# A change to a kernel

A Trainium2 kernel in raw Bass. Each change is traced through the code before it is run; then its result is given, and at the end why.

## The inputs

From the reference program:

~~~python
D_MODEL = 1024
BATCH = 1
SEQ = 256
DEPTH = 1
NORM_EPS = 1e-6
L2_EPS = 1e-6
ROPE_THETA = 500000.0
NEG_INF = -1e30
GDN_HEADS = 8
GDN_DK = 128
GDN_DV = 128
GDN_CONV = 4
GDN_CHUNK = 64
NSA_HEADS = 8
NSA_GROUPS = 2
NSA_REP = NSA_HEADS // NSA_GROUPS
NSA_DK = 128
NSA_DV = 128
ROT_DIM = NSA_DK // 4
CMP_LEN = 32
CMP_STRIDE = 16
SEL_LEN = 64
SEL_TOPK = 16
WINDOW = 512
Q_BLOCK = 128
SEL_FORCE = 1e4
MEM_LEN = 256
XATTN_HEADS = 4
XATTN_DH = 128
N_EXPERTS = 32
TOP_K = 4
D_EXPERT = D_MODEL
SWIGLU_LIMIT = 7.0
SWIGLU_ALPHA = 1.702
MOE_BLOCK = 256
IN_WIDTHS = (
    GDN_HEADS * GDN_DK,
    GDN_HEADS * GDN_DK,
    GDN_HEADS * GDN_DV,
    GDN_HEADS * GDN_DV,
    GDN_HEADS,
    GDN_HEADS,
    NSA_HEADS * NSA_DK,
    NSA_GROUPS * NSA_DK,
    NSA_GROUPS * NSA_DV,
    NSA_GROUPS * NSA_DK,
    NSA_GROUPS * NSA_DV,
    NSA_GROUPS * NSA_DK,
    NSA_GROUPS * NSA_DV,
    NSA_HEADS * 3,
    D_MODEL,
    D_MODEL,
)
D_IN = sum(IN_WIDTHS)
~~~

The reference program's inputs, by name, type and shape:

~~~text
x: float32 [1, 256, 1024]
mem: float32 [1, 256, 1024]
attn_norm_g: float32 [1, 1024]
w_in: float32 [1, 1024, 8744]
gdn_conv_w: float32 [1, 4, 3072]
gdn_a_log: float32 [1, 8]
gdn_dt_bias: float32 [1, 8]
gdn_norm_g: float32 [1, 128]
cmp_pe_k: float32 [1, 32, 128]
cmp_w1_k: float32 [1, 4096, 128]
cmp_w2_k: float32 [1, 128, 128]
cmp_pe_v: float32 [1, 32, 128]
cmp_w1_v: float32 [1, 4096, 128]
cmp_w2_v: float32 [1, 128, 128]
w_branch_a: float32 [1, 1024, 1024]
w_branch_b: float32 [1, 1024, 1024]
w_mix_out: float32 [1, 1024, 1024]
xattn_norm_g: float32 [1, 1024]
mem_norm_g: float32 [1, 1024]
xattn_w_q: float32 [1, 1024, 512]
xattn_w_kv: float32 [1, 1024, 1024]
xattn_w_o: float32 [1, 512, 1024]
ffn_norm_g: float32 [1, 1024]
router_w: float32 [1, 1024, 32]
router_b: float32 [1, 32]
w_gate_up: float32 [1, 32, 1024, 2048]
b_gate_up: float32 [1, 32, 2048]
w_down: float32 [1, 32, 1024, 1024]
b_down: float32 [1, 32, 1024]
final_norm_g: float32 [1024]
~~~

## The kernel

This version passes the check below. Parts that the changes do not touch are left out, as marked.

~~~python
import math
import numpy as np
import concourse.bass as bass
from concourse import mybir
from contextlib import ExitStack
P = 128
D = 1024
KT = D // P
SEQ = 256
TT = SEQ // P
HEADS = 8
GROUPS = 2
REP = HEADS // GROUPS
DH = 128
CONV = 4
ROT = 32
CMP_LEN, CMP_STRIDE = 32, 16
NCMP = (SEQ - CMP_LEN) // CMP_STRIDE + 1
XH = 4
NE = 32
TOPK = 4
CAP = 64
# ... lines 23 to 28 stand in the diff
C_NQ = C_B + 2 * HEADS
C_KC = C_NQ + D
KV = GROUPS * DH
C_VC, C_KS, C_VS, C_KW, C_VW = (C_KC + KV * i for i in range(1, 6))
# ... lines 33 to 40 stand in the diff
K_EPS = K_SEL + NE
NK = K_EPS + 1
R_ROT, R_COS, R_SIN = 0, ROT, ROT + SEQ
NR = ROT + 2 * SEQ
SLOT = 256
RING = 4
def constants():
    c = np.zeros((P, NK), np.float32)
    j, i = np.meshgrid(np.arange(P), np.arange(P), indexing="ij")
    c[:, K_ID:K_ID + P] = j == i
    c[:, K_TRIU:K_TRIU + P] = j <= i
    c[:, K_STRICT:K_STRICT + P] = j < i
# ... lines 53 to 61 stand in the diff
        c[:, K_CMPA + t * NCMP:K_CMPA + (t + 1) * NCMP] = np.where(ok, 0, NEG)
        c[:, K_CMPM + t * NCMP:K_CMPM + (t + 1) * NCMP] = ok
    c[:, K_E:K_E + NE] = np.arange(NE)
    c[:, K_SEL:K_SEL + NE] = np.arange(P)[:, None] % NE == np.arange(NE)
    c[:, K_EPS] = EPS
    r = np.zeros((ROT, NR), np.float32)
    half = ROT // 2
    for m in range(half):
        r[m + half, R_ROT + m] = -1
        r[m, R_ROT + m + half] = 1
    freq = np.exp(np.float32(-math.log(500000.0)) * np.arange(half, dtype=np.float32) * np.float32(2.0 / ROT))
# ... lines 73 to 79 stand in the diff
    def cols(w, c0, k=KT, n=SLOT):
        return w[:, c0:c0 + n].rearrange("(k p) n -> p k n", p=P)
    w_in = a["w_in"]
# ... lines 83 to 86 left out
    N_LOOP = len(chunks)
    N_MB = len(chunks)
    chunks += [cols(w_in, C_MB + c) for c in range(0, D, SLOT)]
    N_VS = len(chunks)
# ... lines 91 to 107 left out
    N_END = len(chunks)
    ctx = ExitStack()
    with ctx:
        def sb(name, shape, dt=f32):
            return ctx.enter_context(nc.sbuf_tensor(name, shape, dt))
        def sem(name):
            return ctx.enter_context(nc.semaphore(name))
        EXPERT = KT * 2 * D + KT * D
        early = sb("early", [P, EXPERT])
        at = {"early": 0, "mid": 0}
        def part(region, name, *dims, rows=P):
# ... lines 119 to 127 left out
        def E(*dims, rows=P):
            return part(early, "early", *dims, rows=rows)
        X = sb("X", [P, TT, D])
        hT = sb("hT", [P, KT, SEQ])
        C = sb("C", [P, NK])
        R = sb("R", [ROT, NR])
        ring = sb("ring", [P, RING, KT * SLOT])
        big = sb("big", [P, 32, SEQ])
        mb = sb("mb", [P, KT, SEQ])
        xkT = sb("xkT", [P, XH, SEQ])
# ... lines 138 to 150 stand in the diff
        OA = EXPERT - HEADS * SEQ
        rowsA, rowsB, memx, Xn = E(P), E(P), E(TT, D), E(TT, D)
        mT = E(KT, SEQ)
        cT = E(3 * HEADS, SEQ)
        assert at["early"] == CT_END
        raw = E(2, 2, SEQ + CONV - 1)
        cy, csg = E(2, 2 * SEQ), E(2, 2 * SEQ)
        GB = E(2, SEQ, rows=HEADS)
# ... lines 159 to 175 stand in the diff
        oaT = E(HEADS, SEQ)
# ... lines 177 to 183 left out
        S = [E(REP, SEQ) for _ in range(2)]
# ... lines 185 to 202 left out
        names = """c_in rope_in rows_in x_in mem_in wba_in ab_in w2_in rt_in gbrow_in bias_in fg_in out_out
# ... lines 204 to 211 stand in the diff
        lg_mm lg_sub lg_exp lg_ok rk_mm pass_ok prep_ok
# ... lines 213 to 215 left out
        ring_in = [sem(f"ring_in{i}") for i in range(RING)]
        gu_in = [sem(f"gu_in{k}") for k in range(KT)]
# ... lines 218 to 223 stand in the diff
        one = C[:, K_ONES:K_ONES + 1]
        def gain(n):
            return colsA[:, CONV * 24 + 8 * n:CONV * 24 + 8 * n + 8]
        def rw(slot):
            return ring[:, slot, :].rearrange("p (k n) -> p k n", k=KT)
# ... lines 229 to 239 left out
        bselb = M(CAP)
# ... lines 241 to 250 stand in the diff
        at["rt"] = 0
# ... lines 252 to 261 left out
        wg = early[:, 0:KT * 2 * D].rearrange("p (k n) -> p k n", k=KT)
        wd = early[:, KT * 2 * D:EXPERT].rearrange("p (k n) -> p k n", k=KT)
# ... lines 264 to 273 left out
        @block.sync
# ... lines 275 to 315 stand in the diff
                    sp.dma_start(wg[:, k, :], a["w_gate_up"][bass.ds(e, 1), k * P:(k + 1) * P, :].rearrange("o p n -> (o p) n")).then_inc(gu_in[k], 16)
                for k in range(KT):
                    sp.wait_ge(s["dn_used"], n * KT + (k + 1 - KT))
                    sp.dma_start(wd[:, k, :], a["w_down"][bass.ds(e, 1), k * P:(k + 1) * P, :].rearrange("o p n -> (o p) n")).then_inc(dn_in[k], 16)
# ... lines 320 to 336 left out
        def _(pe):
            def mm(out, lhsT, rhs, start=True, stop=True):
                return pe.matmul(out, lhsT, rhs, start=start, stop=stop)
            def tr(out, in_):
                n = in_.shape[0]
                return pe.transpose(out, in_, C[0:n, K_ID:K_ID + n])
            def norm_T(n):
                src = x3n if n == 3 else Xn if n < 2 else x2n
# ... lines 345 to 364 left out
            def chunk(slot, nth, turn, src, tok=False, tiles=2, half=None, kt=KT):
                bank = PB[slot % 2]
                if half in (None, 0):
                    pe.wait_ge(ring_in[slot], nth)
                    pe.wait_ge(s["proj_taken"], turn)
                w = rw(slot) if kt == KT else ring[:, slot, 0:kt * SLOT].rearrange("p (k n) -> p k n", k=kt)
                for i in range(2):
                    if half is not None and i != half:
                        continue
                    for k in range(kt):
                        if tok:
                            last = mm(bank[:, i * SLOT:(i + 1) * SLOT], src[:, k, i * P:(i + 1) * P], w[:, k, :], k == 0, k == kt - 1)
                        else:
                            last = mm(bank[:, i * SEQ:(i + 1) * SEQ], w[:, k, i * P:(i + 1) * P], src[:, k, :], k == 0, k == kt - 1)
                if half in (None, 1):
                    last.then_inc(s["proj_done"], 1)
# ... lines 381 to 388 left out
            for q in range(4):
# ... lines 390 to 462 stand in the diff
                chunk_n(n, hT, tok=True)
            for n in range(N_XKV, N_W1):
                chunk_n(n, mT, tok=n >= N_XKV + 2)
            for v in range(2):
                for l in range(CMP_LEN):
                    n = N_W1 + 2 * v + l // 16
                    if l % 16 == 0:
                        pe.wait_ge(ring_in[n % RING], 16 * (n // RING + 1))
                        if l == 0:
                            pe.wait_ge(s["proj_taken"], n + 1)
# ... lines 473 to 484 left out
            for r in range(6):
                if r >= 2:
                    pe.wait_ge(s["rope_ok"], r - 1)
                src = big[0:ROT, 8 + 2 * r:10 + 2 * r, :] if r < 4 else big[0:ROT, 20 + 2 * (r - 4):22 + 2 * (r - 4), :]
# ... lines 489 to 648 left out
        def _(act):
            def fn(out, in_, f=ACT.Copy, **kw):
                return act.activation(out, in_, f, **kw)
            def norm(n, src, junk):
# ... lines 653 to 667 stand in the diff
            act.drain()
            fn(g1[:, 3, :], g1[:, 2, :], ACT.Ln, bias=one[0:HEADS, :]).then_inc(s["sp_exp"], 1)
            act.wait_ge(s["gc_ok"], 1)
            fn(TP[:, 2, :], g1[:, 0, :], ACT.Exp)
# ... lines 672 to 679 stand in the diff
                    act.wait_ge(s["conv_ok"], 4 * it + (j + 1))
# ... lines 681 to 722 stand in the diff
                fn(mb[:, i:i + 2, :].rearrange("p a b -> p (a b)"), PB[n % 2], ACT.Sigmoid).then_inc(s["proj_taken"], 1)
            fn(big[:, 24:32, :], big[:, 24:32, :], ACT.Sigmoid)
            fn(zs, big[:, 0:8, :], ACT.Sigmoid).then_inc(s["zsig"], 1)
            for n in range(N_VS, N_XKV):
                act.wait_ge(s["proj_done"], n + 1)
                fn(vtok[:, n - N_VS, :, :].rearrange("p a b -> p (a b)"), PB[n % 2]).then_inc(s["proj_taken"], 1)
            for n in range(N_XKV, N_W1):
                act.wait_ge(s["proj_done"], n + 1)
                i = n - N_XKV
                if i < 2:
                    fn(xkT[:, 2 * i:2 * i + 2, :].rearrange("p a b -> p (a b)"), PB[n % 2]).then_inc(s["proj_taken"], 1)
                else:
                    fn(xv[:, :, (i - 2) * SLOT:(i - 1) * SLOT], PB[n % 2].rearrange("p (a b) -> p a b", b=SLOT)).then_inc(s["proj_taken"], 1)
# ... lines 736 to 741 stand in the diff
            act.wait_ge(s["cs_max"], 1)
            fn(sc, sc, ACT.Exp).then_inc(s["cs_exp"], 1)
# ... lines 744 to 787 left out
            act.wait_ge(s["proj_taken"], N_END + 2)
            norm(3, X, x3n)
            act.wait_ge(s["lg_sub"], 1)
            fn(gate, lw, ACT.Exp).then_inc(s["lg_exp"], 1)
            def experts(t):
                act.wait_ge(s["pgt_mm"], t + 1)
                fn(PGT.rearrange("p a b c -> p (a b c)"), PB[2]).then_inc(s["pgt_ok"], 1)
                for e in range(2):
                    act.wait_ge(s["act_g"], 2 * t + (e + 1))
                    fn(sg, gg, ACT.Sigmoid, scale=ALPHA).then_inc(s["act_s"], 1)
                    act.wait_ge(s["ht_mm"], 2 * t + (e + 1))
# ... lines 799 to 804 stand in the diff
            many = act.value_load(npass[0:1, 0:1], min_val=0, max_val=SEQ)
# ... lines 806 to 811 left out
        def _(dve):
            dr = dve.drain
            def tt(out, a0, a1, op):
                return dve.tensor_tensor(out, a0, a1, op)
            def ts(out, a0, s1, op, s2=None, op2=None):
                return dve.tensor_scalar(out, a0, s1, s2, op) if op2 is None else dve.tensor_scalar(out, a0, s1, s2, op, op2)
            def stt(out, a0, sc_, a1, op, op2):
                return dve.scalar_tensor_tensor(out, a0, sc_, a1, op, op2)
            def bc(v, n):
# ... lines 821 to 828 stand in the diff
                    last = ts(dst[:, t, :], src[:, t, :], stat[:, n, 2, t:t + 1], ALU.mult)
# ... lines 830 to 876 left out
            scale_rows(1, memx, Xn)
# ... lines 878 to 926 stand in the diff
                    win = big[:, 16 + 2 * v + g, :].rearrange("p (m b) -> p b m", b=CMP_STRIDE)
# ... lines 928 to 935 left out
            stt(flat2(oaT), flat2(oaT), colsB[:, 2 * CMP_LEN:2 * CMP_LEN + 1], flat2(zs), ALU.mult, ALU.mult).then_inc(s["z_ok"], 1)
# ... lines 937 to 942 left out
            for r in range(6):
                i = 8 + 2 * r if r < 4 else 20 + 2 * (r - 4)
                src = big[0:ROT, i:i + 2, :]
# ... lines 946 to 958 left out
            r1, r2 = small[:, 32:48], small[:, 48:64]
# ... lines 960 to 976 left out
            def maxima(i):
# ... lines 978 to 983 left out
                src = psum[:, o:o + REP * w].rearrange("p (a b) -> p a b", b=w)
# ... lines 985 to 1135 left out
            last.then_inc(s["fin_ok"], 1)
        @block.gpsimd
# ... lines 1138 to 1143 stand in the diff
                for j in range(RING):
# ... lines 1145 to 1163 stand in the diff
            pool.tensor_copy(bspl, btmp)
            pool.drain()
            tt(btmp, btmp, bspl, ALU.subtract)
            pool.drain()
            pool.tensor_copy(bmid, btmp)
            pool.drain()
            tt(btmp, btmp, bmid, ALU.subtract)
            pool.drain()
            pool.tensor_copy(bspl[NE:2 * NE, :], bmid[NE:2 * NE, :])
            pool.drain()
            pool.tensor_copy(bspl[2 * NE:3 * NE, :], btmp[2 * NE:3 * NE, :]).then_inc(s["prep_ok"], 1)
# ... lines 1175 to 1179 left out
def kernel(**inputs):
# ... lines 1181 to 1183 left out
    arrays = {}
# ... lines 1185 to 1191 stand in the diff
    r = run_bass_kernel_spmd(nc, [{"in_" + n: v for n, v in arrays.items()}], core_ids=[0])
    return r.results[0]["out"]
~~~

## The check

Each version is built for the chip and then run in the instruction-level simulator with its race detector on. The run must end, and the outputs must be finite and agree with the reference within bounds. A version can fail by a data race, a semaphore race, a deadlock, NaN or inf, wrong values, a read of memory that it has not written, or a refusal by the build. The simulator fills memory that was never written with NaN and refuses most reads of bytes that still belong to an earlier tile. The race detector takes semaphore waits and drains, with what follows from them, as order. Queue order serves between TensorE's matmuls and transposes, except in the row-tile case below; on another engine it does not order a compute instruction's write after an earlier compute instruction's read, whatever the distance. It also counts as data races, when nothing orders them, two engines on one PSUM bank and 32-partition quadrant, reads included; two matmuls from different row tiles of one tiling mode into one bank and quadrant; and two Pool instructions in which different Q7 cores both read or both write the same 16 partitions, the cores being counted from each operand's start partition. A wait on an engine's compute instruction covers its earlier compute instructions. Most reads of SBUF or PSUM bytes last written under another tensor's name are refused, padding included.

## Change 1, to the kernel above

~~~diff
--- before.py
+++ after.py
@@ -23,6 +23,7 @@
 EPS = 1e-6
 NEG = -1e30
 LIMIT, ALPHA = 7.0, 1.702
+FILL = (3, 5)
 LEVELS = 7
 SCALE = DH ** -0.5
 C_B = 4 * D
@@ -33,8 +34,7 @@
 C_NG = C_KC + 6 * KV
 C_MA = C_NG + 3 * HEADS
 C_MB = C_MA + D
-K_ID, K_TRIU, K_STRICT, K_ONES, K_ZERO, K_CAUSAL, K_IOTA, K_LEVEL = (P * i for i in range(8))
-K_CMPA = K_LEVEL + LEVELS * P
+K_ID, K_TRIU, K_STRICT, K_ONES, K_ZERO, K_CAUSAL, K_IOTA, K_CMPA = (P * i for i in range(8))
 K_CMPM = K_CMPA + TT * NCMP
 K_E = K_CMPM + TT * NCMP
 K_SEL = K_E + NE
@@ -53,9 +53,10 @@
     c[:, K_ONES:K_ONES + P] = 1
     c[:, K_CAUSAL:K_CAUSAL + P] = np.where(i <= j, 0, NEG)
     c[:, K_IOTA:K_IOTA + P] = i % CAP
+    lv = np.zeros((P, LEVELS * P), np.float32)
     for n in range(LEVELS):
         s = 1 << n
-        c[:, K_LEVEL + n * P:K_LEVEL + (n + 1) * P] = (j // (2 * s) == i // (2 * s)) & (j // s % 2 == 0) & (i // s % 2 == 1)
+        lv[:, n * P:(n + 1) * P] = (j // (2 * s) == i // (2 * s)) & (j // s % 2 == 0) & (i // s % 2 == 1)
     for t in range(TT):
         q = t * P + np.arange(P)[:, None]
         ok = np.arange(NCMP)[None] * CMP_STRIDE + CMP_LEN - 1 <= q
@@ -73,7 +74,7 @@
     ang = np.arange(SEQ, dtype=np.float32)[None] * freq[:, None].astype(np.float32)
     r[:, R_COS:R_COS + SEQ] = np.tile(np.cos(ang), (2, 1))
     r[:, R_SIN:R_SIN + SEQ] = np.tile(np.sin(ang), (2, 1))
-    return c, r
+    return c, lv, r
 def build(nc, a, dbg=None):
     f32, bf16, i32 = mybir.dt.float32, mybir.dt.bfloat16, mybir.dt.int32
     ALU, ACT, AX = mybir.AluOpType, mybir.ActivationFunctionType, mybir.AxisListType
@@ -138,13 +139,17 @@
         xv = sb("xv", [P, TT, XH * DH])
         colsA = sb("colsA", [P, P])
         colsB = sb("colsB", [P, 2 * CMP_LEN + 1])
-        w_ba = sb("w_ba", [P, KT, 2 * HEADS])
-        w_ng = sb("w_ng", [P, KT, 3 * HEADS])
+        bspl = sb("bspl", [3 * NE, 3 * D], bf16)[:, :]
         w_rt = sb("w_rt", [P, KT, NE])
         TK = sb("TK", [P, 4, TT, HEADS])
         gates = sb("gates", [P, TT, 3 * HEADS])
         stat = sb("stat", [P, 5, 3, TT])
         small = sb("small", [P, 96])
+        levels = mb[:, :, :].rearrange("p a b -> p (a b)")[:, 0:LEVELS * P]
+        eG = xkT[:, :, :].rearrange("p a b -> p (a b)").rearrange("p (h n) -> p h n", n=P)
+        xvf = xv[:, :, :].rearrange("p a b -> p (a b)")
+        w_ba = xvf[:, 0:KT * 2 * HEADS].rearrange("p (k n) -> p k n", k=KT)
+        w_ng = xvf[:, KT * 2 * HEADS:KT * 5 * HEADS].rearrange("p (k n) -> p k n", k=KT)
         STAGE = 2 * P + 2 * TT * D
         MT_END = STAGE + KT * SEQ
         CT_END = MT_END + 3 * HEADS * SEQ
@@ -159,17 +164,17 @@
         TP = E(4, SEQ, rows=HEADS)
         g1 = E(4, SEQ, rows=HEADS)
         abias = E(4, rows=HEADS)
-        gates_end = at["early"]
         at["early"] = 0
-        sqq, sqk, vst, lnq, lnk = (E(2 * SEQ) for _ in range(5))
-        qn, kn = E(2, TT, P), E(2, TT, P)
-        vb, qd = E(4, P), E(2, P)
+        EDm, EDB = E(HEADS, TT, P), E(HEADS, TT, P)
         assert at["early"] <= STAGE
         at["early"] = CT_END
-        dd, EDm, QKm, AT, LT, M1s, Tm, Um = (E(4, P) for _ in range(8))
-        kd, eG, S1, vn = E(4, P), E(2, P), E(2, P), E(2, P)
-        u, wT, sqo, lno = LT, M1s, dd, Tm
-        at["early"] = max(at["early"], gates_end)
+        QKm, AT, kd, vb, Um = ([E(4, P) for _ in range(2)] for _ in range(5))
+        qd = [E(2, P) for _ in range(2)]
+        LT, M1s, Tm, dd, u, sqo, lno = (E(4, P) for _ in range(7))
+        wT, S1, vn = E(2, P), E(2, P), E(2, P)
+        assert at["early"] <= OA
+        sq, lnr, ddh = QKm, AT, [kd[0][:, 2 * i:2 * i + 2, :] for i in range(2)]
+        at["early"] = OA - HEADS * 2 * SEQ - 16
         GBrow = E(HEADS, 2 * SEQ, rows=1)
         assert at["early"] <= OA
         at["early"] = OA
@@ -204,8 +209,8 @@
         cols_tr cols_ok sq_n rinv_n xn_n tr_n hT_n
         ba_mm ba_sig sp_lin sp_exp gc_ok gc_exp tp_ok tp_tr tk_ok pads
         proj_done proj_taken conv_ok sig_ok mul_ok
-        body_free sq_ok ss_mm rinv_g qk_ok pre_mm dd_ok ed_ok u0_ok t0_mm t0_ok lt_ok m1_mm m1_ok c_mm tu_ok
-        u_mm u_ok w_ok s_mm s_ok ws_mm vn_ok o_mm sqo_ok so_mm lno_ok
+        lv_in sq_ok ss_mm rinv_g qk_ok bc_mm dd_ok ed_ok tab_ok pre_mm qkm_ok kd_ok vt_mm vb_ok u0_ok qd_ok t0_mm t0_ok lt_ok m1_mm m1_ok c_mm tu_ok
+        u_mm u_ok w_ok s_mm s_ok ws_mm vn_ok o_mm sqo_ok so_mm lno_ok oa_ok
         blk_ok w1_act w2_mm w2_ok qcopy rope_mm rope_ok
         sc_mm sc_read mx_ok ex_ok pn_ok tp_mm tp_taken cs_mm cs_max cs_exp cs_ok ct_mm ct_ok pv_mm pv_ok
         zsig z_ok mixed
@@ -218,6 +223,8 @@
         dn_in = [sem(f"dn_in{k}") for k in range(KT)]
         psum = ctx.enter_context(nc.psum_tensor("psum", [P, 8 * 512], f32))
         PB = [psum[:, 512 * i:512 * (i + 1)] for i in range(8)]
+        def flat2(v):
+            return v.rearrange("p a b -> p (a b)")
         ident = C[:, K_ID:K_ID + P]
         ones = C[:, K_ONES:K_ONES + P]
         eps = C[:, K_EPS:K_EPS + 1]
@@ -241,10 +248,10 @@
         assert at["mid"] <= 32 * SEQ
         rflat = ring[:, :, :].rearrange("p a b -> p (a b)")
         B3 = 3 * NE
-        btmp = rflat[0:B3, 0:3 * D]
-        bmid = rflat[0:B3, 3 * D:3 * D + 3 * D // 2].bitcast(bf16)
-        bspl = rflat[0:B3, 3 * D + 3 * D // 2:6 * D].bitcast(bf16)
-        fgb = rflat[:, 6 * D:7 * D]
+        DN0 = KT * 2 * D
+        btmp = early[0:B3, DN0:DN0 + 3 * D]
+        bmid = early[0:B3, DN0 + 3 * D:DN0 + 3 * D + 3 * D // 2].bitcast(bf16)
+        fgb = rflat[:, 0:D]
         bselv = bselb.bitcast(bf16)
         rb = small[0:1, 0:NE]
         mbf = mb[:, :, :].rearrange("p a b -> p (a b)")
@@ -275,41 +282,34 @@
         def _(sp):
             sp.dma_start(X[:, :, :], a["x"].rearrange("o (t p) d -> p (o t) d", p=P)).then_inc(s["x_in"], 16)
             sp.dma_start(C[:, :], a["tab"]).then_inc(s["c_in"], 16)
-            sp.dma_start(rowsA[0:CONV * 24, :], a["gdn_conv_w"].rearrange("t (c d) -> (t c) d", d=P)).then_inc(s["rows_in"], 16)
-            for n, g in enumerate(("attn_norm_g", "xattn_norm_g", "mem_norm_g", "ffn_norm_g")):
-                sp.dma_start(rowsA[CONV * 24 + 8 * n:CONV * 24 + 8 * n + 8, :], a[g].rearrange("o (c d) -> (o c) d", d=P)).then_inc(s["rows_in"], 16)
-            sp.dma_start(rowsB[0:32, :], a["cmp_pe_k"]).then_inc(s["rows_in"], 16)
-            sp.dma_start(rowsB[32:64, :], a["cmp_pe_v"]).then_inc(s["rows_in"], 16)
-            sp.dma_start(rowsB[64:65, :], a["gdn_norm_g"]).then_inc(s["rows_in"], 16)
-            sp.dma_start(w_ba[:, :, :], cols(w_in, C_B, n=2 * HEADS)).then_inc(s["wba_in"], 16)
-            sp.dma_start(w_ng[:, :, :], cols(w_in, C_NG, n=3 * HEADS)).then_inc(s["wba_in"], 16)
-            sp.dma_start(abias[:, 0:1], a["gdn_a_log"].rearrange("o h -> h o")).then_inc(s["ab_in"], 16)
-            sp.dma_start(abias[:, 1:2], a["gdn_dt_bias"].rearrange("o h -> h o")).then_inc(s["ab_in"], 16)
             sp.dma_start(memx, a["mem"].rearrange("o (t p) d -> p (o t) d", p=P)).then_inc(s["mem_in"], 16)
-            sp.dma_start(R[:, :], a["rope"]).then_inc(s["rope_in"], 16)
             for n, src in enumerate(chunks):
                 if n >= RING:
                     sp.wait_ge(s["proj_done"], n - RING + 1)
                 k = src.shape[1]
                 dst = ring[:, n % RING, 0:k * src.shape[2]].rearrange("p (k n) -> p k n", k=k)
                 sp.dma_start(dst, src).then_inc(ring_in[n % RING], 16)
-                if n == N_LOOP:
-                    sp.wait_ge(s["body_free"], 5)
+                if n == RING:
+                    sp.dma_start(levels, a["levels"]).then_inc(s["lv_in"], 16)
+                    sp.dma_start(R[:, :], a["rope"]).then_inc(s["rope_in"], 16)
+                if n == N_VS:
+                    sp.wait_ge(s["oa_ok"], 4)
                     sp.dma_start(w2[:, 0, :], a["cmp_w2_k"]).then_inc(s["w2_in"], 16)
                     sp.dma_start(w2[:, 1, :], a["cmp_w2_v"]).then_inc(s["w2_in"], 16)
                     sp.dma_start(w_rt[:, :, :], a["router_w"].rearrange("(k p) n -> p k n", p=P)).then_inc(s["rt_in"], 16)
                     sp.dma_start(rb, a["router_b"]).then_inc(s["rt_in"], 16)
             sp.wait_ge(s["pv_ok"], 4)
             sp.wait_ge(s["mixed"], 1)
-            for k in range(KT):
-                sp.dma_start(wg[:, k, :], a["w_gate_up"][0, k * P:(k + 1) * P, :]).then_inc(gu_in[k], 16)
-            for k in range(KT):
-                sp.dma_start(wd[:, k, :], a["w_down"][0, k * P:(k + 1) * P, :]).then_inc(dn_in[k], 16)
-            sp.wait_ge(s["proj_done"], N_END)
             for i in range(3):
                 sp.dma_start(btmp[i * NE:(i + 1) * NE, 0:2 * D], a["b_gate_up"]).then_inc(s["bias_in"], 16)
                 sp.dma_start(btmp[i * NE:(i + 1) * NE, 2 * D:3 * D], a["b_down"]).then_inc(s["bias_in"], 16)
+            for k in range(KT):
+                sp.dma_start(wg[:, k, :], a["w_gate_up"][0, k * P:(k + 1) * P, :]).then_inc(gu_in[k], 16)
+            sp.wait_ge(s["proj_done"], N_END)
             sp.dma_start(fgb, a["final_norm_g"].rearrange("(o d) -> o d", o=1).to_broadcast([P, D])).then_inc(s["fg_in"], 16)
+            sp.wait_ge(s["prep_ok"], 1)
+            for k in range(KT):
+                sp.dma_start(wd[:, k, :], a["w_down"][0, k * P:(k + 1) * P, :]).then_inc(dn_in[k], 16)
             def expert(n, e):
                 for k in range(KT):
                     sp.wait_ge(s["gu_used"], n * KT + (k + 1 - KT))
@@ -390,73 +390,122 @@
                 for t in range(TT):
                     last = tr(PB[6][:, (q * TT + t) * HEADS:(q * TT + t + 1) * HEADS], TP[:, q, t * P:(t + 1) * P])
             last.then_inc(s["tp_tr"], 1)
+            filled = [0]
+            def fill(count):
+                for j in range(filled[0], min(filled[0] + count, 2 * KT * (N_LOOP - 12))):
+                    n, i, k = 12 + j // (2 * KT), j // KT % 2, j % KT
+                    if (i, k) == (0, 0):
+                        pe.wait_ge(ring_in[n % RING], 16 * (n // RING + 1))
+                        pe.wait_ge(s["proj_taken"], n + 1)
+                    last = mm(PB[n % 2][:, i * SEQ:(i + 1) * SEQ], rw(n % RING)[:, k, i * P:(i + 1) * P], hT[:, k, :], k == 0, k == KT - 1)
+                    if (i, k) == (1, KT - 1):
+                        last.then_inc(s["proj_done"], 1)
+                filled[0] += count
             pe.wait_ge(s["gbrow_in"], 16 * HEADS)
-            pe.wait_ge(s["tk_ok"], 1)
-            with pe.Fori(0, HEADS // 2) as b:
-                def fill(i):
-                    j, half = divmod(i, 2)
-                    chunk(j, 16 * b + 16 * 4, 4 * b + (13 + j), hT, half=half)
-                pe.wait_ge(s["sq_ok"], b + 1)
-                mm(PB[2][:, :], ones, sqq)
-                mm(PB[3][:, :], ones, sqk).then_inc(s["ss_mm"], 1)
-                fill(0)
-                pe.wait_ge(s["qk_ok"], b + 1)
-                for h in range(2):
-                    mm(PB[4 + h][:, :], C[0:1, K_ONES:K_ONES + P], GBrow[0:1, bass.ds(2 * b + h, 1), :].rearrange("p a b -> p (a b)"))
-                for h in range(2):
-                    for t in range(TT):
-                        m = slice((2 * h + t) * P, (2 * h + t + 1) * P)
-                        mm(PB[6][:, m], kn[:, h, t, :], kn[:, h, t, :])
-                        mm(PB[7][:, m], kn[:, h, t, :], qn[:, h, t, :])
-                        tr(PB[2][:, m], kn[:, h, t, :])
-                        last = tr(PB[3][:, m], vst[:, (2 * h + t) * P:(2 * h + t + 1) * P])
-                last.then_inc(s["pre_mm"], 1)
-                fill(1)
+            for i in range(HEADS):
+                pe.wait_ge(s["sq_ok"], i + 1)
+                if i >= 2:
+                    pe.wait_ge(s["rinv_g"], i - 1)
+                mm(PB[4 + i % 2], ones, flat2(sq[i % 2])).then_inc(s["ss_mm"], 1)
+                if i >= 2:
+                    pe.wait_ge(s["tab_ok"], i - 1)
+                mm(PB[2 + i % 2], C[0:1, K_ONES:K_ONES + P], GBrow[0:1, i, :]).then_inc(s["bc_mm"], 1)
+                fill(8)
+            def before(b, part):
+                if part == 0:
+                    if b == 0:
+                        pe.wait_ge(s["qk_ok"], HEADS)
+                        pe.wait_ge(s["rinv_g"], HEADS)
+                    elif b >= 2:
+                        pe.wait_ge(s["oa_ok"], b - 1)
+                    for h in range(2):
+                        for t in range(TT):
+                            m, k, q = slice((2 * h + t) * P, (2 * h + t + 1) * P), HEADS + 2 * b + h, 2 * b + h
+                            f = slice(t * P, (t + 1) * P)
+                            mm(PB[5][:, m], cT[:, k, f], cT[:, k, f])
+                            mm(PB[6][:, m], cT[:, k, f], cT[:, q, f])
+                            last = tr(PB[7][:, m], cT[:, k, f])
+                    last.then_inc(s["pre_mm"], 1)
+                else:
+                    pe.wait_ge(s["kd_ok"], b + 1)
+                    for h in range(2):
+                        for t in range(TT):
+                            last = tr(PB[7][:, (2 * h + t) * P:(2 * h + t + 1) * P], cT[:, 2 * HEADS + 2 * b + h, t * P:(t + 1) * P])
+                    last.then_inc(s["vt_mm"], 1)
+            def after(b, part):
+                B = b % 2
+                if part == 0:
+                    pe.wait_ge(s["tu_ok"], 6 * b + 6)
+                    if b < 3:
+                        pe.wait_ge(s["qkm_ok"], b + 2)
+                    for m in range(4):
+                        mm(PB[5][:, m * P:(m + 1) * P], Um[B][:, m, :], vb[B][:, m, :])
+                    for h in range(2):
+                        last = mm(PB[6][:, h * P:(h + 1) * P], kd[B][:, 2 * h + 1, :], Um[B][:, 2 * h + 1, :])
+                    last.then_inc(s["u_mm"], 1)
+                elif part == 1:
+                    pe.wait_ge(s["u_ok"], b + 1)
+                    if b < 3:
+                        pe.wait_ge(s["vb_ok"], b + 2)
+                    for h in range(2):
+                        last = mm(PB[7][:, h * P:(h + 1) * P], kd[B][:, 2 * h, :], u[:, 2 * h, :])
+                    last.then_inc(s["s_mm"], 1)
+                elif part == 2:
+                    pe.wait_ge(s["w_ok"], b + 1)
+                    pe.wait_ge(s["s_ok"], b + 1)
+                    for h in range(2):
+                        last = mm(PB[6][:, h * P:(h + 1) * P], wT[:, h, :], S1[:, h, :])
+                    last.then_inc(s["ws_mm"], 1)
+                elif part == 3:
+                    pe.wait_ge(s["vn_ok"], b + 1)
+                    for h in range(2):
+                        o = PB[5][:, h * SEQ:(h + 1) * SEQ]
+                        mm(o[:, 0:P], u[:, 2 * h, :], QKm[B][:, 2 * h, :])
+                        mm(o[:, P:SEQ], S1[:, h, :], qd[B][:, h, :], True, False)
+                        last = mm(o[:, P:SEQ], vn[:, h, :], QKm[B][:, 2 * h + 1, :], False, True)
+                    last.then_inc(s["o_mm"], 1)
+                else:
+                    pe.wait_ge(s["sqo_ok"], b + 1)
+                    mm(PB[7], ones, flat2(sqo)).then_inc(s["so_mm"], 1)
+            def side(b, gap):
+                if b and gap < 5:
+                    after(b - 1, gap)
+                if b < 3 and gap in (6, 8):
+                    before(b + 1, (gap - 6) // 2)
+            before(0, 0)
+            fill(6)
+            before(0, 1)
+            fill(6)
+            for b in range(HEADS // 2):
+                B = b % 2
                 pe.wait_ge(s["u0_ok"], b + 1)
                 for m in range(4):
-                    last = tr(PB[2][:, m * P:(m + 1) * P], Um[:, m, :])
+                    last = tr(PB[2][:, m * P:(m + 1) * P], Um[B][:, m, :])
                 last.then_inc(s["t0_mm"], 1)
+                fill(2)
                 pe.wait_ge(s["t0_ok"], b + 1)
                 for lv in range(1, LEVELS):
                     pe.wait_ge(s["lt_ok"], 6 * b + lv)
                     if lv > 1:
-                        pe.wait_ge(s["tu_ok"], 6 * b + (lv - 1))
+                        pe.wait_ge(s["tu_ok"], 6 * b + lv - 1)
                     for m in range(4):
                         last = mm(PB[2][:, m * P:(m + 1) * P], LT[:, m, :], Tm[:, m, :])
                     last.then_inc(s["m1_mm"], 1)
-                    if 2 <= 1 + lv <= 7:
-                        fill(1 + lv)
+                    side(b, 2 * lv - 2)
+                    fill(FILL[0])
                     pe.wait_ge(s["m1_ok"], 6 * b + lv)
                     if lv < LEVELS - 1:
                         for m in range(4):
-                            mm(PB[3][:, m * P:(m + 1) * P], Um[:, m, :], M1s[:, m, :])
+                            mm(PB[3][:, m * P:(m + 1) * P], Um[B][:, m, :], M1s[:, m, :])
                     for m in range(4):
-                        last = mm(PB[4][:, m * P:(m + 1) * P], M1s[:, m, :], Um[:, m, :])
+                        last = mm(PB[4][:, m * P:(m + 1) * P], M1s[:, m, :], Um[B][:, m, :])
                     last.then_inc(s["c_mm"], 1)
-                pe.wait_ge(s["tu_ok"], 6 * b + 6)
-                for m in range(4):
-                    mm(PB[2][:, m * P:(m + 1) * P], Um[:, m, :], vb[:, m, :])
-                for h in range(2):
-                    last = mm(PB[3][:, h * P:(h + 1) * P], kd[:, 2 * h + 1, :], Um[:, 2 * h + 1, :])
-                last.then_inc(s["u_mm"], 1)
-                pe.wait_ge(s["u_ok"], b + 1)
-                for h in range(2):
-                    last = mm(PB[4][:, h * P:(h + 1) * P], kd[:, 2 * h, :], u[:, 2 * h, :])
-                last.then_inc(s["s_mm"], 1)
-                pe.wait_ge(s["w_ok"], b + 1)
-                pe.wait_ge(s["s_ok"], b + 1)
-                for h in range(2):
-                    last = mm(PB[5][:, h * P:(h + 1) * P], wT[:, h, :], S1[:, h, :])
-                last.then_inc(s["ws_mm"], 1)
-                pe.wait_ge(s["vn_ok"], b + 1)
-                for h in range(2):
-                    o = PB[6][:, h * SEQ:(h + 1) * SEQ]
-                    mm(o[:, 0:P], u[:, 2 * h, :], QKm[:, 2 * h, :])
-                    mm(o[:, P:SEQ], S1[:, h, :], qd[:, h, :], True, False)
-                    last = mm(o[:, P:SEQ], vn[:, h, :], QKm[:, 2 * h + 1, :], False, True)
-                last.then_inc(s["o_mm"], 1)
-                pe.wait_ge(s["sqo_ok"], b + 1)
-                mm(PB[7][:, :], ones, sqo.rearrange("p a b -> p (a b)")).then_inc(s["so_mm"], 1)
+                    side(b, 2 * lv - 1)
+                    fill(FILL[1])
+            for part in range(5):
+                after(3, part)
+                fill(3)
+            fill(16 * N_LOOP)
             for n in range(N_MB, N_VS):
                 chunk_n(n, hT)
             for n in range(N_VS, N_XKV):
@@ -653,15 +702,19 @@
                 for t in range(TT):
                     fn(junk[:, t, :], src[:, t, :], ACT.Square, accum_out=stat[:, n, 0, t:t + 1])
                 act.drain()
+                if n == 0:
+                    act.wait_ge(s["c_in"], 16)
                 fn(stat[:, n, 1, :], stat[:, n, 0, :], ACT.Ln, scale=1.0 / D, bias=eps)
                 act.drain()
                 fn(stat[:, n, 2, :], stat[:, n, 1, :], ACT.Exp, scale=-0.5).then_inc(s["rinv_n"], 1)
+            act.sem_inc(s["proj_taken"], 2)
             act.wait_ge(s["x_in"], 16)
-            act.wait_ge(s["c_in"], 16)
+            act.preload_act_table_set("natural_log_exp_and_others")
             norm(0, X, Xn)
             act.wait_ge(s["ba_mm"], 1)
             fn(GB[:, 1, :], PB[6][0:HEADS, 0:SEQ], ACT.Sigmoid)
             fn(gates[:, :, :], PB[7][:, 0:TT * 3 * HEADS].rearrange("p (t n) -> p t n", t=TT), ACT.Sigmoid).then_inc(s["ba_sig"], 1)
+            act.preload_act_table_set("natural_log_exp_and_others")
             act.wait_ge(s["sp_lin"], 1)
             fn(g1[:, 2, :], g1[:, 1, :], ACT.Exp, scale=-1.0)
             fn(abias[:, 2:3], abias[:, 0:1], ACT.Exp)
@@ -672,8 +725,8 @@
             fn(g1[:, 2, :], GB[:, 0, :], ACT.Exp).then_inc(s["gc_exp"], 1)
             for h in range(HEADS):
                 act.dma_start(GBrow[:, h, :], GB[h:h + 1, :, :].rearrange("p a b -> p (a b)")).then_inc(s["gbrow_in"], 16)
-            act.sem_inc(s["proj_taken"], 2)
             act.wait_ge(s["pads"], 1)
+            act.preload_act_table(ACT.Sigmoid)
             with act.Fori(0, 3) as it:
                 for j in range(RING):
                     act.wait_ge(s["proj_done"], 4 * it + (j + 1))
@@ -681,42 +734,60 @@
                     fn(raw[:, j % 2, :, CONV - 1:], PB[j % 2].rearrange("p (a b) -> p a b", b=SEQ)).then_inc(s["proj_taken"], 1)
                     act.wait_ge(s["conv_ok"], 4 * it + (j + 3))
                     fn(csg[:, j % 2, :], cy[:, j % 2, :], ACT.Sigmoid).then_inc(s["sig_ok"], 1)
+            act.preload_act_table_set("natural_log_exp_and_others")
             act.wait_ge(s["mem_in"], 16)
             act.wait_ge(s["tr_n"], 4)
             norm(1, memx, Xn)
-            with act.Fori(0, HEADS // 2) as b:
-                def out(j):
-                    act.wait_ge(s["proj_done"], 4 * b + (13 + j))
-                    fn(big[:, bass.ds(8 * b + 2 * j, 2), :].rearrange("p a b -> p (a b)"), PB[j % 2]).then_inc(s["proj_taken"], 1)
-                act.wait_ge(s["ss_mm"], b + 1)
-                fn(lnq, PB[2], ACT.Ln, bias=eps)
-                fn(lnk, PB[3], ACT.Ln, bias=eps)
+            taken = iter(range(12, N_LOOP))
+            def out(count=1):
+                for _ in range(count):
+                    n = next(taken, None)
+                    if n is not None:
+                        act.wait_ge(s["proj_done"], n + 1)
+                        fn(flat2(big[:, 2 * (n - 12):2 * (n - 12) + 2, :]), PB[n % 2]).then_inc(s["proj_taken"], 1)
+            for i in range(HEADS):
+                act.wait_ge(s["ss_mm"], i + 1)
+                if i >= 2:
+                    act.wait_ge(s["qk_ok"], i - 1)
+                fn(flat2(lnr[i % 2]), PB[4 + i % 2], ACT.Ln, bias=eps)
                 act.drain()
-                fn(lnq, lnq, ACT.Exp, scale=-0.5)
-                fn(lnk, lnk, ACT.Exp, scale=-0.5).then_inc(s["rinv_g"], 1)
-                act.wait_ge(s["dd_ok"], b + 1)
-                fn(EDm.rearrange("p a b -> p (a b)"), dd.rearrange("p a b -> p (a b)"), ACT.Exp)
-                for h in range(2):
-                    last = fn(eG[:, h, :], PB[4 + h][:, P:SEQ], ACT.Exp)
-                last.then_inc(s["ed_ok"], 1)
-                out(0)
+                fn(lnr[i % 2], lnr[i % 2], ACT.Exp, scale=-0.5).then_inc(s["rinv_g"], 1)
+                act.wait_ge(s["dd_ok"], i + 1)
+                fn(EDm[:, i, :, :], ddh[i % 2], ACT.Exp)
+                fn(eG[:, i, :], PB[2 + i % 2][:, P:SEQ], ACT.Exp).then_inc(s["ed_ok"], 1)
+                if i % 2:
+                    out()
+            def after(b, part):
+                if part == 0:
+                    act.wait_ge(s["u_mm"], b + 1)
+                    fn(flat2(u), PB[5]).then_inc(s["u_ok"], 1)
+                elif part == 1:
+                    act.wait_ge(s["s_mm"], b + 1)
+                    fn(flat2(S1), PB[7][:, 0:SEQ]).then_inc(s["s_ok"], 1)
+                elif part == 3:
+                    act.wait_ge(s["o_mm"], b + 1)
+                    fn(flat2(sqo), PB[5], ACT.Square).then_inc(s["sqo_ok"], 1)
+                elif part == 4:
+                    act.wait_ge(s["so_mm"], b + 1)
+                    fn(flat2(lno), PB[7], ACT.Ln, scale=1.0 / DH, bias=eps)
+                    act.drain()
+                    fn(lno, lno, ACT.Exp, scale=-0.5).then_inc(s["lno_ok"], 1)
+            for b in range(HEADS // 2):
                 act.wait_ge(s["t0_mm"], b + 1)
-                fn(Tm.rearrange("p a b -> p (a b)"), PB[2]).then_inc(s["t0_ok"], 1)
+                fn(flat2(Tm), PB[2]).then_inc(s["t0_ok"], 1)
                 for lv in range(1, LEVELS):
                     act.wait_ge(s["m1_mm"], 6 * b + lv)
-                    fn(M1s.rearrange("p a b -> p (a b)"), PB[2]).then_inc(s["m1_ok"], 1)
+                    fn(flat2(M1s), PB[2]).then_inc(s["m1_ok"], 1)
+                    if b and 2 * lv - 2 < 5:
+                        after(b - 1, 2 * lv - 2)
                     if lv % 2 == 0:
-                        out(lv // 2)
-                act.wait_ge(s["u_mm"], b + 1)
-                fn(u.rearrange("p a b -> p (a b)"), PB[2]).then_inc(s["u_ok"], 1)
-                act.wait_ge(s["s_mm"], b + 1)
-                fn(S1.rearrange("p a b -> p (a b)"), PB[4][:, 0:SEQ]).then_inc(s["s_ok"], 1)
-                act.wait_ge(s["o_mm"], b + 1)
-                fn(sqo.rearrange("p a b -> p (a b)"), PB[6], ACT.Square).then_inc(s["sqo_ok"], 1)
-                act.wait_ge(s["so_mm"], b + 1)
-                fn(lno.rearrange("p a b -> p (a b)"), PB[7], ACT.Ln, scale=1.0 / DH, bias=eps)
-                act.drain()
-                fn(lno, lno, ACT.Exp, scale=-0.5).then_inc(s["lno_ok"], 1)
+                        out()
+                    if b and 2 * lv - 1 < 5:
+                        after(b - 1, 2 * lv - 1)
+            for part in range(5):
+                after(3, part)
+            out(N_LOOP)
+            act.preload_act_table(ACT.Sigmoid)
             for n in range(N_MB, N_VS):
                 act.wait_ge(s["proj_done"], n + 1)
                 i = 2 * (n - N_MB)
@@ -736,6 +807,7 @@
             for v in range(2):
                 act.wait_ge(s["proj_done"], N_W1 + 2 * v + 2)
                 fn(s1g[:, v, :], PB[v][:, 0:GROUPS * NCMP], ACT.Sigmoid).then_inc(s["proj_taken"], 2)
+            act.preload_act_table_set("natural_log_exp_and_others")
             act.wait_ge(s["w2_mm"], 1)
             fn(ccT, PB[0][:, 0:GROUPS * NCMP])
             fn(vc, PB[0][0:NCMP, 64:64 + KV].rearrange("p (a b) -> p a b", b=DH)).then_inc(s["w2_ok"], 1)
@@ -799,6 +871,7 @@
                     fn(hTt.rearrange("p a b -> p (a b)"), PB[2]).then_inc(s["ht_ok"], 1)
                     act.wait_ge(s["dn_used"], 16 * t + 8 * (e + 1))
                     fn(ys, PB[3]).then_inc(s["y_ok"], 1)
+            act.preload_act_table(ACT.Sigmoid)
             with act.Fori(0, NE // 2) as t:
                 experts(t)
             act.wait_ge(s["pass_ok"], 1)
@@ -821,8 +894,6 @@
                 return v.unsqueeze(len(v.shape)).to_broadcast([*v.shape, n])
             def mid(v, n):
                 return v.unsqueeze(1).to_broadcast([v.shape[0], n, *v.shape[1:]])
-            def flat2(v):
-                return v.rearrange("p a b -> p (a b)")
             def scale_rows(n, src, dst):
                 dve.wait_ge(s["rinv_n"], n + 1)
                 for t in range(TT):
@@ -878,49 +949,78 @@
             norm_out(1, mT)
             dve.wait_ge(s["tp_tr"], 1)
             dve.tensor_copy(TK[:, :, :, :].rearrange("p a b c -> p (a b c)"), PB[6][:, 0:4 * TT * HEADS]).then_inc(s["tk_ok"], 1)
-            dr().then_inc(s["body_free"], 1)
-            with dve.Fori(0, HEADS // 2) as b:
-                dve.wait_ge(s["rinv_g"], b + 1)
-                stt(qn.rearrange("p a b c -> p (a b c)"), flat2(cT[:, bass.ds(2 * b, 2), :]), SCALE, lnq, ALU.mult, ALU.mult)
-                tt(kn.rearrange("p a b c -> p (a b c)"), flat2(cT[:, bass.ds(2 * b + HEADS, 2), :]), lnk, ALU.mult).then_inc(s["qk_ok"], 1)
-                dve.wait_ge(s["pre_mm"], b + 1)
-                def tk(q, t, h):
-                    return TK[:, q, t, bass.ds(2 * b + h, 1)]
-                for h in range(2):
-                    for t in range(TT):
-                        last = ts(dd[:, 2 * h + t, :], PB[4 + h][:, t * P:(t + 1) * P], tk(1, t, h), ALU.subtract, 0.0, ALU.min)
+            for i in range(HEADS):
+                dve.wait_ge(s["bc_mm"], i + 1)
+                if i >= 2:
+                    dve.wait_ge(s["ed_ok"], i - 1)
+                for t in range(TT):
+                    last = ts(ddh[i % 2][:, t, :], PB[2 + i % 2][:, t * P:(t + 1) * P], TK[:, 1, t, i:i + 1], ALU.subtract, 0.0, ALU.min)
                 last.then_inc(s["dd_ok"], 1)
-                for h in range(2):
-                    for t in range(TT):
-                        m = 2 * h + t
-                        ts(kd[:, m, :], PB[2][:, m * P:(m + 1) * P], tk(2 + t, t, h), ALU.mult)
-                        ts(vb[:, m, :], PB[3][:, m * P:(m + 1) * P], tk(0, t, h), ALU.mult)
-                dve.wait_ge(s["ed_ok"], b + 1)
-                tt(EDm, EDm, mid(C[:, K_TRIU:K_TRIU + P], 4), ALU.mult)
-                tt(qd, qn[:, :, 1, :], eG, ALU.mult)
+                dve.wait_ge(s["rinv_g"], i + 1)
+                f = flat2(cT[:, 2 * i:2 * i + 2, :])
+                if i < 4:
+                    stt(f, f, SCALE, flat2(lnr[i % 2]), ALU.mult, ALU.mult).then_inc(s["qk_ok"], 1)
+                else:
+                    tt(f, f, flat2(lnr[i % 2]), ALU.mult).then_inc(s["qk_ok"], 1)
+                dve.wait_ge(s["ed_ok"], i + 1)
+                tt(EDm[:, i, :, :], EDm[:, i, :, :], mid(C[:, K_TRIU:K_TRIU + P], TT), ALU.mult)
                 dr()
-                tt(flat2(QKm), flat2(EDm), PB[7], ALU.mult)
-                tt(flat2(AT), flat2(EDm), PB[6], ALU.mult)
-                dr()
-                for h in range(2):
-                    v = AT[:, 2 * h:2 * h + 2, :]
-                    tt(flat2(v), flat2(v), PB[4 + h][:, SEQ:2 * SEQ], ALU.mult)
-                dr()
-                tt(dd, AT, mid(C[:, K_LEVEL:K_LEVEL + P], 4), ALU.mult)
-                dr()
-                tt(Um, mid(ident, 4), dd, ALU.subtract).then_inc(s["u0_ok"], 1)
+                tt(flat2(EDB[:, i, :, :]), flat2(EDm[:, i, :, :]), PB[2 + i % 2][:, SEQ:2 * SEQ], ALU.mult).then_inc(s["tab_ok"], 1)
+            def before(b, part):
+                B = b % 2
+                e = slice(2 * b, 2 * b + 2)
+                if part == 0:
+                    dve.wait_ge(s["pre_mm"], b + 1)
+                    tt(flat2(AT[B]), EDB[:, e, :, :].rearrange("p a b c -> p (a b c)"), PB[5], ALU.mult)
+                    tt(flat2(QKm[B]), EDm[:, e, :, :].rearrange("p a b c -> p (a b c)"), PB[6], ALU.mult).then_inc(s["qkm_ok"], 1)
+                elif part == 1:
+                    for h in range(2):
+                        for t in range(TT):
+                            m = 2 * h + t
+                            last = ts(kd[B][:, m, :], PB[7][:, m * P:(m + 1) * P], TK[:, 2 + t, t, 2 * b + h:2 * b + h + 1], ALU.mult)
+                    last.then_inc(s["kd_ok"], 1)
+                elif part == 2:
+                    dve.wait_ge(s["vt_mm"], b + 1)
+                    for h in range(2):
+                        for t in range(TT):
+                            m = 2 * h + t
+                            last = ts(vb[B][:, m, :], PB[7][:, m * P:(m + 1) * P], TK[:, 0, t, 2 * b + h:2 * b + h + 1], ALU.mult)
+                    last.then_inc(s["vb_ok"], 1)
+                    tt(dd, AT[B], mid(levels[:, 0:P], 4), ALU.mult)
+                elif part == 3:
+                    dr()
+                    tt(Um[B], mid(ident, 4), dd, ALU.subtract).then_inc(s["u0_ok"], 1)
+                elif part == 4:
+                    tt(qd[B], cT[:, e, P:SEQ], eG[:, e, :], ALU.mult).then_inc(s["qd_ok"], 1)
+            def after(b, part):
+                if part == 0:
+                    dve.wait_ge(s["u_mm"], b + 1)
+                    dve.tensor_copy(flat2(wT), PB[6][:, 0:SEQ]).then_inc(s["w_ok"], 1)
+                elif part == 2:
+                    dve.wait_ge(s["ws_mm"], b + 1)
+                    tt(vn, u[:, 1:4:2, :], PB[6][:, 0:SEQ].rearrange("p (a b) -> p a b", b=P), ALU.subtract).then_inc(s["vn_ok"], 1)
+                elif part == 4:
+                    dve.wait_ge(s["lno_ok"], b + 1)
+                    tt(flat2(oaT[:, 2 * b:2 * b + 2, :]), flat2(lno), PB[5], ALU.mult).then_inc(s["oa_ok"], 1)
+            dve.wait_ge(s["lv_in"], 16)
+            for part in range(5):
+                before(0, part)
+            for b in range(HEADS // 2):
+                B = b % 2
                 for lv in range(1, LEVELS):
-                    dve.wait_ge(s["c_mm"], 6 * b + lv)
-                    if lv < LEVELS - 1:
-                        tt(flat2(Tm), flat2(Tm), PB[3], ALU.subtract)
-                    tt(flat2(Um), flat2(Um), PB[4], ALU.subtract).then_inc(s["tu_ok"], 1)
-                dve.wait_ge(s["u_mm"], b + 1)
-                dve.tensor_copy(flat2(wT)[:, 0:SEQ], PB[3][:, 0:SEQ]).then_inc(s["w_ok"], 1)
-                dve.wait_ge(s["ws_mm"], b + 1)
-                tt(vn, u[:, 1:4:2, :], PB[5][:, 0:SEQ].rearrange("p (a b) -> p a b", b=P), ALU.subtract).then_inc(s["vn_ok"], 1)
-                dve.wait_ge(s["lno_ok"], b + 1)
-                tt(flat2(oaT[:, bass.ds(2 * b, 2), :]), flat2(lno), PB[6], ALU.mult)
-                dr().then_inc(s["body_free"], 1)
+                    for half in range(2):
+                        gap = 2 * lv - 2 + half
+                        if half:
+                            dve.wait_ge(s["c_mm"], 6 * b + lv)
+                            if lv < LEVELS - 1:
+                                tt(flat2(Tm), flat2(Tm), PB[3], ALU.subtract)
+                            tt(flat2(Um[B]), flat2(Um[B]), PB[4], ALU.subtract).then_inc(s["tu_ok"], 1)
+                        if b and gap < 5:
+                            after(b - 1, gap)
+                        if b < 3 and gap >= 7:
+                            before(b + 1, gap - 7)
+            for part in range(5):
+                after(3, part)
             dve.wait_ge(s["proj_taken"], N_LOOP + 2)
             for v in range(2):
                 for g in range(GROUPS):
@@ -1138,6 +1238,17 @@
         def _(pool):
             def tt(out, a0, a1, op=ALU.mult):
                 return pool.tensor_tensor(out, a0, a1, op)
+            for n, src in ((0, "gdn_conv_w"), *enumerate(("attn_norm_g", "xattn_norm_g", "mem_norm_g", "ffn_norm_g"), 1)):
+                r0, r1 = (0, CONV * 24) if n == 0 else (CONV * 24 + 8 * n - 8, CONV * 24 + 8 * n)
+                v = a[src].rearrange("t (c d) -> (t c) d", d=P)
+                pool.dma_start(rowsA[r0:r1, :], v).then_inc(s["rows_in"], 16)
+            pool.dma_start(rowsB[0:32, :], a["cmp_pe_k"]).then_inc(s["rows_in"], 16)
+            pool.dma_start(rowsB[32:64, :], a["cmp_pe_v"]).then_inc(s["rows_in"], 16)
+            pool.dma_start(rowsB[64:65, :], a["gdn_norm_g"]).then_inc(s["rows_in"], 16)
+            pool.dma_start(w_ba, cols(w_in, C_B, n=2 * HEADS)).then_inc(s["wba_in"], 16)
+            pool.dma_start(w_ng, cols(w_in, C_NG, n=3 * HEADS)).then_inc(s["wba_in"], 16)
+            pool.dma_start(abias[:, 0:1], a["gdn_a_log"].rearrange("o h -> h o")).then_inc(s["ab_in"], 16)
+            pool.dma_start(abias[:, 1:2], a["gdn_dt_bias"].rearrange("o h -> h o")).then_inc(s["ab_in"], 16)
             pool.sem_inc(s["mul_ok"], 2)
             pool.memset(raw, 0.0).then_inc(s["pads"], 1)
             with pool.Fori(0, 3) as it:
@@ -1145,19 +1256,20 @@
                     pool.wait_ge(s["sig_ok"], 4 * it + (j + 1))
                     tt(cT[:, bass.ds(8 * it + 2 * j, 2), :].rearrange("p a b -> p (a b)"), cy[:, j % 2, :], csg[:, j % 2, :]).then_inc(s["mul_ok"], 1)
             pool.drain()
-            with pool.Fori(0, HEADS // 2) as b:
-                pool.wait_ge(s["body_free"], b + 1)
-                q, k, v = (cT[:, bass.ds(2 * b + i * HEADS, 2), :].rearrange("p a b -> p (a b)") for i in range(3))
-                tt(sqq, q, q)
-                tt(sqk, k, k)
-                pool.tensor_copy(vst, v).then_inc(s["sq_ok"], 1)
+            for i in range(HEADS):
+                if i >= 2:
+                    pool.wait_ge(s["ss_mm"], i - 1)
+                f = flat2(cT[:, 2 * i:2 * i + 2, :])
+                tt(flat2(sq[i % 2]), f, f).then_inc(s["sq_ok"], 1)
+            pool.wait_ge(s["lv_in"], 16)
+            for b in range(HEADS // 2):
                 pool.wait_ge(s["u0_ok"], b + 1)
                 for lv in range(1, LEVELS):
-                    if lv > 1:
-                        pool.wait_ge(s["m1_mm"], 6 * b + (lv - 1))
-                    m = C[:, K_LEVEL + lv * P:K_LEVEL + (lv + 1) * P]
-                    tt(LT, AT, m.unsqueeze(1).to_broadcast([P, 4, P])).then_inc(s["lt_ok"], 1)
-            pool.wait_ge(s["body_free"], 5)
+                    if lv > 1 or b:
+                        pool.wait_ge(s["m1_mm"], 6 * b + lv - 1)
+                    m = levels[:, lv * P:(lv + 1) * P]
+                    tt(LT, AT[b % 2], m.unsqueeze(1).to_broadcast([P, 4, P])).then_inc(s["lt_ok"], 1)
+            pool.wait_ge(s["oa_ok"], 4)
             pool.wait_ge(s["proj_taken"], N_LOOP + 2)
             pool.tensor_copy(qr, big[:, 8:16, :]).then_inc(s["qcopy"], 1)
             pool.wait_ge(s["bias_in"], 16 * 6)
@@ -1185,7 +1297,7 @@
     for name in ["x", "mem", "final_norm_g"] + _DEPTH:
         v = np.ascontiguousarray(inputs[name])
         arrays[name] = v[0] if name in _DEPTH and name not in _ROWS else v
-    arrays["tab"], arrays["rope"] = constants()
+    arrays["tab"], arrays["levels"], arrays["rope"] = constants()
     aps = {n: nc.dram_tensor("in_" + n, v.shape, mybir.dt.from_np(v.dtype), kind="ExternalInput").ap() for n, v in arrays.items()}
     aps["out"] = nc.dram_tensor("out", (1, SEQ, D), mybir.dt.float32, kind="ExternalOutput").ap()
     build(nc, aps)
~~~

### Trace

1. Hunks in order.
- FILL and a separate `levels` input; the K_ table shrinks.
- `bspl` becomes its own tensor; `levels` aliases mb, `eG` xkT, `w_ba`/`w_ng` xv.
- `early` is laid out again (EDm, EDB, pairs QKm, AT, kd, vb, Um, qd; sq, lnr, ddh aliases; GBrow moved).
- The semaphore list changes; btmp/bmid move to early, fgb to ring 0:D.
- SP: small loads leave, levels/R at n==RING, `oa_ok` gate at N_VS, bias before weights, wd after `prep_ok`.
- PE/ACT/DVE/Pool: the Fori body becomes an 8-trip preparation loop plus a pipelined four-block loop using banks 2-7, with fills on banks 0/1.
- ACT: early `sem_inc(proj_taken, 2)`, table preloads. Pool issues the small DMAs.

2. SBUF space. Per partition in bytes: early 98304, X 8192, hT 8192, C 1021 columns = 4084, R 2176, ring 32768, big 32768, mb 8192, xkT 4096, xv 4096, colsA 512, colsB 260, bspl 6144, w_rt 1024, TK 256, gates 192, stat 120, small 384, npass 4. The sum is 211764, near 211840 with 32-byte padding. About 208 KiB is usable, so it fits by about 1,000 bytes. The Trainium skill's SBUF page gives about 208 KiB usable on trn2.

3. Layout of early. STAGE=4352, CT_END=12544, EXPERT=24576, OA=22528. EDm+EDB=4096, below STAGE. From 12544: five pairs 5120 -> 17664, qd 512 -> 18176, seven 512s -> 21760, three 256s -> 22528 = OA, so the assert holds exactly. GBrow is 18416..22512; abias ends near 18192. No overlap with the gate temporaries.

4. Does EDm/EDB overwrite memx/Xn while they are used? ACT writes EDm after `dd_ok`, which DVE raises after `norm_out(1, mT)`; EDB is DVE's later write. Closed.

5. Does sq/lnr/ddh hit raw, cy, csg? Pool writes sq[0] after its sig_ok 12 wait and drain; sig_ok 12 follows conv_ok 14, so the conv reads of raw are past. ACT's lnr write waits ss_mm, DVE's ddh write waits bc_mm, both behind sq_ok 1. Closed.

6. GBrow against dd, LT, Tm, u: dd is first written by DVE after bc_mm 8; LT follows u0_ok; Tm follows t0_mm. Closed.

7. Preparation loop, i=0, 2, 7. Bank 4+i%2: PE waits `rinv_g` i-1, so ACT's Ln of i-2 is done. Bank 2+i%2: PE waits `tab_ok` i-1; that DVE multiply waited ed_ok, so the eG read is done too. DVE reads bank 2 for dd, then ACT reads it after dd_ok, then DVE after ed_ok: never together. cT is scaled after rinv_g, behind the Pool square. sq reuse waits ss_mm i-1, lnr reuse qk_ok i-1, ddh reuse ed_ok i-1.

8. Removed `tk_ok` wait. Bank 6 is next written in before(0,0) after qk_ok 8, which is later on DVE than the TK copy. Banks 2-5: could DVE still be reading norm_T(1)'s transposes when PE writes bank 4 at i=0? norm_T's bank choice and any hT_n wait are in omitted lines. No guess; this stays as residual risk.

9. Fills against outs (N_LOOP=28, 256 matmuls). Chunk n needs proj_taken n+1. Chunks 12, 13 start on 12+2 taken. Chunk 14 at i=4 needs out(12), given at ACT i=1 once chunk 12 ends at PE i=1. Chunk 16 starts at j=64 and needs out(14), given at i=5. After the preludes j=76. Block 0: chunk 17 at lv1; out(16) at lv2 precedes chunk 18 at lv3; out(17) at lv4 precedes chunk 19 at lv5. Block 2 starts chunk 24 (j=192) in lv2's second fill; out(22) comes after m1_ok of lv2, no circle. Block 3 starts chunk 27 (j=240) in lv2, out(25) likewise. Sixteen outs in all. No deadlock.

10. Interleaved stages. PE gap 6 issues before(b+1,0), DVE consumes at gap 7; PE gap 8 waits kd_ok, DVE raises it at gap 8, before the lv5 c_mm wait. After-stages: ws_mm at PE gap 2, vn at DVE gap 2, o_mm at PE gap 3. No cross wait closes a circle.

11. Banks 5, 6, 7: before(b,0) waits oa_ok b-1 for b>=2; for b=1 PE has passed u0_ok 1, later than DVE's reads through vb. after(b,0) waits qkm_ok b+2, after(b,1) vb_ok b+2; for b=3 tu_ok 24 covers oa_ok 3. Banks 3/4 at the next lv1 follow tu_ok 6b+6 in side(b+1,0).

12. Reuse and same-engine reads on DVE. AT then dd: the vt_mm wait lies behind kd_ok, later than AT. dd then Um: `dr()`. Um at lv1: the c_mm wait. AT[B] for b+2 follows c_mm, hence lt_ok of block b. kd[B] follows ws_mm. qd is covered by vn_ok. LT waits m1_mm 6b+lv-1.

13. The last oaT multiply lost its drain before the `stt` on oaT. That stt also needs sigmoid times z; the lines before it are omitted, and whether one drains is not shown.

14. Aliases. levels: DMA before use by lv_in; mb is overwritten only after all lt_ok. eG in xkT: eG is read before vn_ok, and xkT chunks come after. w_ba/w_ng in xv: read early by PE. The slices 128 and 320 match 8*16 and 8*24. rows_in still gets eight DMAs.

15. Tail. btmp/bmid end at DN0+4608 < 8192; wd waits prep_ok, raised by the last Pool copy. Pool needs only bias_in, raised earlier on SP. fgb waits proj_done N_END. SP's oa_ok gate at N_VS holds no chunk that block work needs.

16. Forecast: no fault follows from printed lines. The riskiest new access closed on print is PE's rewrite of banks 5-7 under the interleaving, closed by `pe.wait_ge(s["qkm_ok"], b + 2)`, `pe.wait_ge(s["vb_ok"], b + 2)` and `oa_ok`. What remains is the omitted norm_T banks and the lost drain, each of which would be a data race.

Verdict before the run: it passes the check (chance of passing: 66 in 100).

### Result

The version failed with a data race.

~~~text
RaceCondition: Single-core race (core 0)
READ(TK) without proper synchronization with prior op WRITE(TK) which is DVE instruction #122, but this READ is only synchronized with DVE instructions through #121.
Prior Instruction I-3667 : DVE TensorCopy wait:S[tp_tr]>=1 out=[dt.float32@TK_set:[[64, 128], [1, 64]]] in=[dt.float32@psum_set+3072:[[4096, 128], [1, 64]]]  update:S[tk_ok]++1
Current Instruction I-3669 : DVE TensorScalarPtr wait:S[bc_mm]>=1 out=[dt.float32@early_set+14592:[[24576, 128], [1, 128]]] in=[dt.float32@psum_set+1024:[[4096, 128], [1, 128]], dt.float32@TK_set+16:[[64, 128], [1, 1]], 0] op0=AluOpType.subtract reverse0=False op1=AluOpType.min reverse1=False apply_transpose=False is_tensor_scalar_addr=False is_scalar_tensor_tensor=False is_tensor_tensor_scan=False negate_second_output=False 
  F
~~~

## Why change 1 failed

Another version passed the same check. Against the failing version:

~~~diff
--- before.py
+++ after.py
@@ -793,6 +793,7 @@
                 i = 2 * (n - N_MB)
                 fn(mb[:, i:i + 2, :].rearrange("p a b -> p (a b)"), PB[n % 2], ACT.Sigmoid).then_inc(s["proj_taken"], 1)
             fn(big[:, 24:32, :], big[:, 24:32, :], ACT.Sigmoid)
+            act.wait_ge(s["oa_ok"], 4)
             fn(zs, big[:, 0:8, :], ACT.Sigmoid).then_inc(s["zsig"], 1)
             for n in range(N_VS, N_XKV):
                 act.wait_ge(s["proj_done"], n + 1)
@@ -949,6 +950,7 @@
             norm_out(1, mT)
             dve.wait_ge(s["tp_tr"], 1)
             dve.tensor_copy(TK[:, :, :, :].rearrange("p a b c -> p (a b c)"), PB[6][:, 0:4 * TT * HEADS]).then_inc(s["tk_ok"], 1)
+            dr()
             for i in range(HEADS):
                 dve.wait_ge(s["bc_mm"], i + 1)
                 if i >= 2:
~~~

The DVE copy that fills `TK` is followed directly by the preparation loop, whose first `ts(ddh[i % 2][:, t, :], ...)` takes `TK[:, 1, t, i:i + 1]` as its scalar. The message names this pair: I-3667 writes `TK`, and I-3669 reads column 16 of it.

The change deleted `dr().then_inc(s["body_free"], 1)` after the copy and `pe.wait_ge(s["tk_ok"], 1)` on PE. In the earlier kernel that drain stood between copy and readers, and PE held its block work until `tk_ok`. Now the reader waits only for `bc_mm` 1. PE raises that after `gbrow_in` and `sq_ok` 1, neither of which follows the copy. So the reader is ordered through DVE #121 and the copy is #122.

The rule is the checker's, confirmed by the message: DVE queue order does not order a read after a write; a wait or drain must.

The added `dr()` stands between the copy and every `TK` read. It is an explicit drain and cures the order. The repair's other line, `act.wait_ge(s["oa_ok"], 4)` before the write of `zs`, has no part in the reported pair, since it acts on ACT long after these reads.

A chip is exposed too. The Trainium skill's VectorE page says a same-engine read-after-write is not safe by itself, and measured a `[P,1]` `tensor_reduce` result read stale as the next instruction's scalar. A `tensor_copy` feeding that scalar was not run.

The trace in hindsight. Step 8 went wrong. It took up "Removed `tk_ok` wait" but asked about bank 6, the copy's source, and never about `TK`, its destination. Step 12, on same-engine reads on DVE, starts at `AT` and skips the `TK` read. Step 1 does not list the removed `body_free` drain. Step 16's forecast that no fault follows from the printed lines was therefore false.

The printed diff was enough: it shows `dve.tensor_copy(TK...)`, the deleted `dr()`, and the loop whose only wait before its first read of `TK` is `bc_mm`. Following `bc_mm` back through PE gives `gbrow_in` and `sq_ok`, not `tk_ok`.

Step 13 suspected the lost drain before the `stt` on `oaT`. The repair adds `act.wait_ge(s["oa_ok"], 4)` before ACT writes `zs` and raises `zsig`, so a DVE wait on `zsig` before that `stt` would follow the last `oaT` multiply; whether DVE waits there is in lines left out, and the failing run stopped at `TK`, so it reports nothing on this place. Step 8's question on the banks of `norm_T` remained a suspicion: the repair adds nothing there, and the version that passed drew no report. That does not settle the chip. The fill counts of step 9 recount correctly.

To carry over. When a restructured loop drops a drain or a wait after a Vector instruction, check the tensor that instruction writes as well as the one it reads: the next Vector reader, scalar operands included, needs a drain or a wait that really follows the write.
